# A change to a kernel

A Trainium2 kernel in Tile. Each change is traced through the code before it is run; then its result is given, and at the end why.

## The inputs

From the reference program:

~~~python
D_MODEL = 1024
BATCH = 1
SEQ = 1024
DEPTH = 1
DEC_BATCH = 8
DEC_SEQ = 8
PAST_LEN = 4096
PAGE_SIZE = 128
HEAD_DIM = 64
ATTN_W = D_MODEL // 2
CONV_W = D_MODEL // 4
POOL_W = D_MODEL - ATTN_W - CONV_W
MIX_W = ATTN_W + CONV_W + POOL_W
N_Q_HEADS = ATTN_W // HEAD_DIM
N_KV_HEADS = 2
Q_PER_KV = N_Q_HEADS // N_KV_HEADS
KV_W = N_KV_HEADS * HEAD_DIM
N_BRANCH = 3
CONV_HEADS = CONV_W // HEAD_DIM
CONV_K = 3
CONV_BUF = CONV_K - 1
POOL_WINDOWS = (2, 4, 8, 16)
POOL_GROUPS = len(POOL_WINDOWS)
POOL_GW = POOL_W // POOL_GROUPS
POOL_BUF = max(POOL_WINDOWS) - 1
CMP_BLOCK = 32
CMP_STRIDE = 16
SLC_BLOCK = 64
N_SLC = 16
WINDOW = 512
SLC_QBLOCK = 64
WIN_QBLOCK = 128
FFN_HIDDEN = -(-(8 * D_MODEL) // (3 * 256)) * 256
IN_WIDTHS = (ATTN_W,) + (KV_W,) * 6 + (N_Q_HEADS * N_BRANCH,) + (CONV_W,) * 3 + (POOL_W,)
IN_W = sum(IN_WIDTHS)
IN_SPLITS = tuple(np.cumsum(IN_WIDTHS)[:-1].tolist())
EPS = 1e-6
NEG = -1e30
FORCE = 1e4
ATTN_SCALE = HEAD_DIM ** -0.5
~~~

The reference program's inputs, by name, type and shape:

~~~text
x_prompt: float32 [1, 1024, 1024]
x_sample: float32 [8, 8, 1024]
cache_nsa_kv: float32 [1, 320, 128, 4, 2, 64]
state_win_kv: float32 [1, 8, 512, 2, 2, 64]
state_conv: float32 [1, 8, 2, 256]
state_pool: float32 [1, 8, 15, 256]
page_table: int32 [8, 32]
c_prompt: float32 [1, 1024]
c_sample: float32 [8, 1024]
norm_mix: float32 [1, 1024]
norm_ffn: float32 [1, 1024]
w_ada: float32 [1, 1024, 6144]
b_ada: float32 [1, 6144]
w_in: float32 [1, 1024, 2328]
w_out: float32 [1, 1024, 1024]
q_norm: float32 [1, 64]
k_norm: float32 [1, 3, 64]
cmp_pe: float32 [1, 2, 32, 64]
cmp_w1: float32 [1, 2, 2048, 64]
cmp_w2: float32 [1, 2, 64, 64]
conv_w: float32 [1, 3, 256]
conv_bias: float32 [1, 256]
pool_w: float32 [1, 4, 64, 64]
pool_scale: float32 [1, 256]
w_up: float32 [1, 1024, 5632]
w_down: float32 [1, 2816, 1024]
~~~

## The kernel

This version passes the check below. Parts that the changes do not touch are left out, as marked.

~~~python
from contextlib import ExitStack
import concourse.bass as bass
import concourse.tile as tile
from concourse import mybir
from concourse._compat import with_exitstack
F32 = mybir.dt.float32
F32R = mybir.dt.float32r
BF16 = mybir.dt.bfloat16
I32 = mybir.dt.int32
AF = mybir.ActivationFunctionType
OP = mybir.AluOpType
AX = mybir.AxisListType
PSUM = bass.MemoryType.PSUM
DRAM = bass.MemoryType.DRAM
P = 128
D = 1024
KT = D // P
SEQ = 1024
NB = 8
NT = 8
NS = NB * NT
T = SEQ + NS
# ... lines 23 to 36 left out
NEG = -1e30
FORCE = 1e4
MARGIN = 1.2
AHEAD = 2000
# ... lines 41 to 47 stand in the diff
ORDER = ["q0", "q1", "q2", "q3", "ks", "kw", "kc", "vc", "cg0", "ch0", "bg0", "cg1", "ch1", "bg1", "p0", "p1"]
OUT_SHAPES = {
    "yT": (P, KT, T),
    "kcvcT": (P, 2, T),
# ... lines 52 to 59 left out
class Kernel:
    def __init__(self, ctx, tc, ins, outs):
# ... lines 62 to 64 left out
        self.table = None
        self.tasks = []
    def use(self, eng, cost, ready=0.0, table=None):
        if table is not None and table != self.table:
            self.table = table
            cost += 1.3
        self.t[eng] = max(self.t[eng], ready) + cost
        return self.t[eng]
    def spawn(self, prio, gen):
        self.tasks.append([prio if callable(prio) else lambda: prio, 0.0, gen])
    def run(self, *tasks):
        for prio, gen in tasks:
# ... lines 77 to 83 stand in the diff
            try:
                task[1] = next(task[2]) or 0.0
            except StopIteration:
                self.tasks.remove(task)
    def hold(self, test):
        n = 0
        while not test():
            n += 1
            assert n < 100000
            yield self.t["pe"] + 0.25
# ... lines 94 to 138 left out
    def combine(self, out, a, b, op, n, ready=0.0, eng=None):
        cost = {"dve": 0.06 + n * 0.00107, "pool": 0.06 + n * 0.0023}
        if eng is None:
            eng = min(cost, key=lambda e: max(self.t[e], ready) + cost[e])
# ... lines 143 to 157 left out
    def pool(self, name, side="right", **kw):
        return self.tc.tile_pool(name=name, bufs=1, side=side, reuse_waits="tile", **kw)
    def constants(self):
        nc, i = self.nc, self.i
        c = self.ctx.enter_context(self.pool("const", "left"))
        self.c = c
        self.dram = self.ctx.enter_context(self.tc.tile_pool(name="dram", bufs=1, space=DRAM))
# ... lines 165 to 168 left out
        self.pt = c.tile([1, NB * PAGES], I32, name="pt")
# ... lines 170 to 186 left out
        self.w2 = load("w2", [P, 64])
# ... lines 188 to 202 left out
    def pool_counts(self):
        nc, c = self.nc, self.c
        with self.pool("ctmp") as tp:
            pc = tp.tile([P, 16], F32, name="pc")
            nc.gpsimd.iota(pc, pattern=[[1, 16]], base=1, channel_multiplier=0, allow_small_or_imprecise_dtypes=True)
            pm = tp.tile([P, 2, 16], F32, name="pm")
# ... lines 209 to 212 left out
    def masks(self, c):
        nc = self.nc
        with self.pool("ctmp") as tp:
            z = tp.tile([P, P], F32, name="z")
            nc.gpsimd.memset(z, 0.0)
            def mask(out, n, pattern, base, cm, op):
                m = tp.tile([P, P], F32, name="m", bufs=3)
# ... lines 220 to 222 left out
            self.m_slc = c.tile([P, SEQ], BF16, name="m_slc")
            nc.gpsimd.memset(self.m_slc, 0.0)
            mask(self.m_slc[:, SEQ - P:], P, [[-1, P]], 0, 1, OP.is_ge)
# ... lines 226 to 228 left out
            nc.vector.tensor_copy(self.m_edge[:, 4 * P:], self.m_slc[:, SEQ - P:])
            self.m_cmp = c.tile([P, 63], BF16, name="m_cmp")
            nc.gpsimd.memset(self.m_cmp, 0.0)
            mask(self.m_cmp[:, 55:], 8, [[-16, 8]], -15, 1, OP.is_ge)
            self.rowok = c.tile([P, 1], F32, name="rowok")
# ... lines 234 to 266 stand in the diff
        w = tp.tile([P, 8], F32, name="w")
        nc.gpsimd.iota(w, pattern=[[1, 8]], base=0, channel_multiplier=0, allow_small_or_imprecise_dtypes=True)
        self.m_win = c.tile([P, 512], BF16, name="m_win")
# ... lines 270 to 276 stand in the diff
        nc.vector.tensor_scalar(self.sel.rearrange("a p r -> a (p r)"), si.rearrange("a p b g t -> a (p b g t)"),
                                0.0, None, op0=OP.is_equal)
        hi = tp.tile([P, 8], F32, name="hi")
        for b2 in range(2):
            nc.gpsimd.iota(hi[64 * b2:64 * b2 + 64], pattern=[[-8, 8]], base=0, channel_multiplier=1,
                           allow_small_or_imprecise_dtypes=True)
        hg = tp.tile([P, 8], F32, name="hg")
# ... lines 284 to 286 left out
    def square_sum(self, pool, ss, x, k, n, ready, width=384, eng="dve"):
# ... lines 288 to 290 left out
        r = self.use("act", 0.09 + n * 0.00084, ready, table="silu")
# ... lines 292 to 294 left out
    def ordered(self, eng, f):
        with self.tc.issue_after(self.order[eng].ins) if eng in self.order else ExitStack():
            self.order[eng] = f()
        return self.order[eng]
    def front(self, h, np_, ap, tp):
# ... lines 300 to 304 left out
        X = lambda dst, src: self.ordered("sp", lambda: nc.sync.dma_start(dst, src))
        w = [tp.tile([P, KT, 280], F32R, name="wt_" + z) for z in ("hi", "lo")]
# ... lines 307 to 309 left out
        A(self.sc, ct, AF.Silu)
        x = [tp.tile([P, KT, 384], F32, name="x0"),
# ... lines 312 to 316 left out
        work = lambda: np_.tile([P, 384], F32, name="n_t", bufs=2)
        size = [384, 384, SEQ - CHUNKS[2][0]]
# ... lines 319 to 348 left out
        def square(c, k):
            n = CHUNKS[c][1]
            t = ss if k == 0 else work()[:, :n]
# ... lines 352 to 361 left out
        def sums(c):
# ... lines 363 to 365 left out
            A(rt[c], m[:, 0:3], AF.Sqrt, bias=self.eps[:, 0:1])
# ... lines 367 to 381 left out
        def hi2(c, k):
            A(h[c][0][:, k, :size[c]], x[c][:, k, :size[c]], AF.Identity, bias=sh[:, k, 0:1])
# ... lines 384 to 393 left out
        def out(j, acc):
            r = rt[j // 3][:, j % 3:j % 3 + 1]
            A(self.vt[:, j, 0:256], acc[:, 0:256], AF.Copy, scale=r)
            A(self.gates[:, j, :], acc[:, 256:280], AF.Copy, scale=r)
# ... lines 398 to 426 left out
        for k in range(KT):
            A(w[0][:, k], raw[k // 4][:, k % 4], AF.Copy, scale=s[:, k, 0:1])
# ... lines 429 to 465 left out
        v = x[2][:, :, SEQ - CHUNKS[2][0]:]
# ... lines 467 to 491 left out
        part = work()[:, 0:280]
# ... lines 493 to 496 left out
        A(self.vt[64:128, 8, 0:256], acc[64:128, 0:256], AF.Copy)
# ... lines 498 to 507 left out
        for d, a, n in ((self.vt, 0, 256), (self.gates, 256, 24)):
            V("scalar_tensor_tensor", d[:, 0:8], m[:, None, a:a + n].to_broadcast([P, 8, n]), float(D // 32), d[:, 0:8],
              op0=OP.mult, op1=OP.add)
        nc.gpsimd.dma_start(self.o["vtok"][0:8].rearrange("j p f -> p j f"), self.vt[:, 0:8])
        nc.gpsimd.dma_start(self.o["vtok"][8, 64:128], self.vt[64:128, 8])
        A(self.gates, self.gates, AF.Sigmoid)
        self.table = "sigmoid"
    def compress_setup(self, pool):
# ... lines 516 to 530 left out
        self.give("b", self.use("dve", 0.1, self.t["pe"]))
        self.pec = self.c.tile([P, 1], F32, name="pec")
        pv = pool.tile([P, 1], F32, name="pe_v")
        nc.vector.tensor_copy(pv[0:64], pa[64:128, 1:2])
# ... lines 535 to 540 stand in the diff
    def gather(self, dst, name, b, p0, n, share=0):
        nc = self.nc
        E = mybir.EngineType
        for eng, et, a, m in ((nc.sync, E.SP, 0, n - share), (nc.gpsimd, E.Pool, n - share, share)):
            if m:
                _, regs = nc.values_load_multi_w_load_instructions(
                    self.pt[0:1, b * PAGES + p0 + a:b * PAGES + p0 + a + m], engines=[et], min_val=0,
                    max_val=NPOOL - 1, skip_runtime_bounds_check_because="page tables hold page numbers of the pool")
# ... lines 549 to 556 left out
    def compress(self, pool, batches, ahead):
        nc = self.nc
        last = batches[-1] * 4 + 3 + ahead
        yield from self.hold(lambda: self.tok_last)
        if not self.compressing:
            self.compressing = True
            yield from self.hold(lambda: self.w_load)
            yield from self.compress_setup(pool)
        for b in batches:
            yield from self.hold(lambda: self.post_free)
            self.post_free = False
            vt = self.pair256(0)
            pre = self.pair256(1)
            nc.vector.memset(pre[:, :, 255:256], 0.0)
            for half in range(2):
                uv = (yield from self.bank_of("S")).rearrange("p (v n) -> p v n", v=2)
                for q in range(2):
# ... lines 574 to 578 left out
                    with self.tc.issue_after(self.tok_last.ins) if i < 2 else ExitStack():
# ... lines 580 to 587 left out
                r = self.compress_evac(uv, vt, pre, half)
            self.spawn(0, self.compress_post(pool, b, vt, pre, r))
# ... lines 590 to 592 left out
    def compress_evac(self, uv, vt, pre, half, n=16):
# ... lines 594 to 596 left out
        vg = vt.rearrange("p g (n c) -> p g n c", c=8)[:, :, dst]
        nc.scalar.activation(vg[0:64], src[64:128, 0], AF.Copy)
        nc.scalar.activation(vg[64:128], src[0:64, 1], AF.Copy)
        pg = pre.rearrange("p g (n c) -> p g n c", c=8)[:, :, dst]
# ... lines 601 to 605 left out
    def compress_prompt(self, pool):
        nc = self.nc
        yield from self.hold(lambda: self.cmp_done == EARLY)
        raw = self.stream_tile()
        dst = raw.rearrange("p n (v k g c) -> p v g n k c", v=2, k=KT, g=2)
        src = self.kcv[:, :, 0:SEQ].rearrange("p v (n c k q) -> p v q n k c", n=8, c=8, k=KT)
# ... lines 612 to 617 left out
        yield from self.hold(lambda: self.post_free)
        self.post_free = False
        vt = self.pair256(0)
        pre = self.pair256(1)
        uv = (yield from self.bank_of("S")).rearrange("p (v n) -> p v n", v=2)
        rv = raw.rearrange("p n (v k c) -> p v k n c", v=2, k=KT)
        for kv in range(2):
            for k in range(KT):
                self.mm(uv[:, kv, 0:P], self.w1[:, kv * KT + k, :], rv[:, kv, k], k == 0, k == KT - 1)
        r = self.compress_evac(uv[:, :, 0:P], vt, pre, 0, 8)
# ... lines 628 to 637 stand in the diff
        o = []
        for t in self.cmp_tags:
            o.append((yield from self.bank_of(t)))
        for kv in range(2):
            s = slice(64 * kv, 64 * kv + 64)
            for g in range(2):
                self.mm(o[kv][64 * g:64 * g + 64, 0:w], self.w2[s, :], vt[s, g, 0:w], True, True)
# ... lines 645 to 658 left out
        if b is None:
            self.tr(m[0:w, 256:256 + P], vc)
            nc.vector.tensor_copy(self.vcp, m[0:w, 256:256 + P])
            key, f = self.kcp, lambda a: a
        else:
# ... lines 664 to 667 left out
            key, f = kv[:, :, 0:P], lambda a: a.rearrange("p (h c) -> p h c", h=2)
        self.use("dve", 0.35, self.t["pe"])
        nc.scalar.activation(sq, m[:, 0:w], AF.Sqrt, bias=self.eps[:, 0:1])
        r = self.use("act", 0.4, self.t["pe"], table="sqrt")
        self.give(self.cmp_tags[0], r)
        nc.vector.reciprocal(sq, sq)
        nc.vector.scalar_tensor_tensor(key, f(ko), self.kgain[:, 0:1], f(sq), op0=OP.mult, op1=OP.mult)
# ... lines 675 to 680 left out
    def weights(self, pool, srcs, bufs=2, raw_bufs=2, lo_eng="dve"):
        nc = self.nc
        st = {"l": 0, "s": 0, "g": 0, "raw": {}, "hl": {}}
# ... lines 684 to 719 left out
    def head_norm(self, pool, out, acc, n, gain, tag="b", done=None):
        nc = self.nc
        with self.tc.high_priority(offset=AHEAD):
# ... lines 723 to 726 left out
        with self.tc.high_priority(offset=AHEAD):
            self.last_mean = self.mm(m[:, :n], self.mean_h, sq[:, :n], True, True)
            self.last_sqrt = nc.scalar.activation(sq[:, :n], m[:, :n], AF.Sqrt, bias=self.eps[:, 0:1])
            r = self.use("act", 0.09 + n * 0.00084, self.t["pe"], table="sqrt")
# ... lines 731 to 737 left out
    def conv_steps(self, pool, j):
        nc = self.nc
        u = pool.tile([P, 2 + SEQ], F32, name="u")
# ... lines 741 to 751 left out
        def ch_(ch, acc):
            c0, n = CHUNKS[ch]
            np_ = min(n, SEQ - c0)
# ... lines 755 to 765 left out
            if ch == 2:
                nc.gpsimd.dma_start(self.o["convP"][:, j], u[:, SEQ:SEQ + 2])
# ... lines 768 to 774 left out
    def pooling_steps(self, pool, j):
# ... lines 776 to 781 left out
        L = 15 + SEQ
        E = L + NB * 23
        e = pool.tile([P, E], F32, name="pe_x")
# ... lines 785 to 787 left out
        def step(ch, acc):
            c0, n = CHUNKS[ch]
            np_ = min(n, SEQ - c0)
# ... lines 791 to 794 left out
            if ch == 2:
                self.spawn(0, finish(r))
        def finish(r):
            nc.gpsimd.dma_start(self.o["poolP"][:, j], e[:, SEQ:SEQ + 15])
            nc.gpsimd.dma_start(self.o["poolS"][:, j], es[:, :, 8:23])
            s = pool.tile([P, E], F32, name="pe_s")
            s2 = pool.tile([P, E], F32, name="pe_s2")
            def double(dst, src, sh, rows):
                nc.vector.tensor_tensor(dst[rows, sh:], src[rows, sh:], src[rows, :E - sh], op=OP.add)
# ... lines 804 to 823 left out
            for c0, n in CHUNKS:
                m = self.bank()
                np_ = min(n, SEQ - c0)
# ... lines 827 to 829 left out
                y = pool.tile([P, 384], F32, name="py")
                nc.scalar.activation(y[:, :n], m[:, :n], AF.Copy, scale=self.poolsc[:, j:j + 1])
# ... lines 832 to 835 left out
    def input_projection(self, h):
        nc = self.nc
        zp_ = self.pool("zout", "left")
        zp = zp_.__enter__()
        self.vt = zp.tile([P, 9, 256], F32, name="vt_")
# ... lines 841 to 843 left out
        norm_, ada_, tok_ = self.pool("norm"), self.pool("ada"), self.pool("tok", "left")
# ... lines 845 to 851 left out
        zq_ = self.pool("zq", "left")
# ... lines 853 to 855 left out
        self.ada2 = self.pool("ada2", "left")
        self.ada_pool = self.ada2.__enter__()
        with self.pool("z", "left") as z:
            load, split, get = self.weights(z, [self.i["win"][ORDER.index(n)] for n in order], raw_bufs=2, bufs=2)
            def tiles(names, step):
                for nm in names:
                    w = get()
                    load()
                    for ch, (c0, n) in enumerate(CHUNKS):
                        yield max(w[2], max(self.h_at[ch]))
                        if nm in PINNED:
                            heads = self.heads
                            acc = self.project(w, h, ch, n, None, range(KT // 2))
                            yield from self.hold(lambda: self.heads > heads)
# ... lines 870 to 879 left out
            def qk(nm, ch, acc, c0, n):
# ... lines 881 to 886 left out
                self.spawn(0, self.head_norm(hn, out, acc, n, gain, done=done))
# ... lines 888 to 901 left out
            self.spawn(0.6, self.up_weights_ahead())
            self.spawn(0.5, self.late_ada())
# ... lines 904 to 906 left out
            self.spawn(lambda: 0.9 if self.octets <= PACE * (self.z_steps - z0) else 1.5, self.compress_more())
# ... lines 908 to 913 left out
            with self.pool("pooling") as pl:
                self.pooled = 0
                for j, names in ((0, ["ks"]), (1, ["kw"])):
# ... lines 917 to 919 left out
                    yield from self.hold(lambda: self.pooled > j)
            yield from self.hold(lambda: self.formed == AHEAD_W)
            yield from tiles(["q0", "q1", "q2", "q3"], qk)
            yield from self.hold(lambda: self.prompt_at and self.heads == 18 and 5 in self.ada_at)
            hn_.__exit__(None, None, None)
        self.ada2.__exit__(None, None, None)
    def up_weights_ahead(self):
# ... lines 927 to 930 left out
        slot = 0
        for j in range(AHEAD_W):
            yield from self.hold(lambda: self.z_steps >= UNIT_STEPS[j])
# ... lines 934 to 1000 left out
    def key_stacks(self):
        nc = self.nc
        for j in range(2):
            kh, kl = self.K[j]
            for a, n, src in ((64, SEQ, self.ksw[:, j, 0:SEQ]), (0, 64, self.kcp)):
                self.stacks_at = self.split(kh[:, a:a + n], kl[:, a:a + n], src, n, eng="pool" if j else "dve")
                yield max(self.t["dve"], self.t["act"]) - 1.0
    def prompt_attention(self, pool):
        units = [(j, half, br) for j in range(8) for half in range(2) for br in ("slc", "win")]
        self.acc = None
        yield self.stacks_at
        for u, (j, half, br) in enumerate(units):
# ... lines 1013 to 1019 stand in the diff
        self.qs = [pool.tile([P, 4, P], F32R, name=x, bufs=2) for x in ("qh", "ql")]
        self.split(*self.qs, self.q[:, :, j * P:(j + 1) * P], 512)
    def scores(self, pool, u, j, half, br):
        nc, qs = self.nc, self.qs
# ... lines 1024 to 1028 left out
        if br == "slc":
            kj, off = 0, (0 if j < 7 else 64)
            seg = [(1, 64 - off, ns)] + ([(0, 0, nc_)] if j < 7 else [])
            lo, hi, mask, m0 = off, 64 + ns, self.m_slc, SEQ - ns - 64
        else:
# ... lines 1034 to 1036 left out
            mask, m0 = (self.m_edge, -64 - w0) if j >= 4 else (self.m_slc, SEQ - ns - 64)
# ... lines 1038 to 1042 left out
            if a == 0:
                parts.append((1, 0, 0, nc_, zc))
            banks.append(([(a, 0, b - a)], parts))
        if br == "win" and j == 7:
# ... lines 1047 to 1058 stand in the diff
                for g in range(2):
                    S.append((yield from self.bank_of("S")))
                def score(g, a, p0, n, z):
                    s = slice(64 * g, 64 * g + 64)
                    return self.mm(S[g][:, p0:p0 + n], qs[z == 2][s, r], K[z == 1][s, a:a + n], z == 0, z == 2)
                self.together([lambda v=(g, *piece, z): score(*v) for piece in pieces for z in range(3) for g in (1, 0)])
                for g in range(2):
                    t[g] = self.t["pe"] + 0.1
                    for (y, col, p0, n, mk) in parts:
                        z = x if y == 0 else 0
                        self.last_evac = nc.vector.tensor_tensor_reduce(out=Pt[:, 2 * g + hl, col:col + n], in0=S[g][:, p0:p0 + n], in1=mk,
                                                       scale=-1.0, scalar=3e38, op0=OP.add, op1=OP.min,
# ... lines 1071 to 1076 left out
            for y, (b, col, n) in enumerate(seg):
                sy = st[:, :, y]
                for g in range(2):
                    Ps = Pt[:, 2 * g + hl, col:col + n]
                    nc.scalar.activation(Ps, Ps, AF.Exp, scale=-1.0, bias=sy[:, g, 0:1], accum_out=sy[:, g, 1:2])
                    ta = self.use("act", 0.14 + n * 0.00042, t[g] + 0.1, table="exp")
# ... lines 1083 to 1088 left out
                for g in range(2):
                    Ps = Pt[:, 2 * g + hl, col:col + n]
# ... lines 1091 to 1096 left out
        self.spawn(0, self.values(pool, u, j, half, br, Pt, seg, ready + 1.2))
    def values(self, pool, u, j, half, br, Pt, seg, ready):
        nc = self.nc
        w0 = max(0, j - 4)
        tiles = []
        for (b, col, n) in seg:
            if b == 0:
                tiles.append((col, n, [self.vcp[0:n, 64 * g:64 * g + 64] for g in range(2)]))
            else:
                for t in range(n // P):
                    kt = t + (w0 if b == 2 else 0)
                    vo = 0 if b == 1 else P
                    tiles.append((col + t * P, P, [self.vt[:, kt, vo + 64 * g:vo + 64 * g + 64] for g in range(2)]))
        yield ready
        yield from self.hold(lambda: self.v_done == u)
        if br == "slc":
# ... lines 1113 to 1116 left out
        def pv():
            pt, _, some = q.pop(0)
            self.together([lambda x=x, n=n, v=v, col=col, g=g: self.mm(
                A[64 * g:64 * g + 64, 0:256], v[g], pt[:n, x, 2 * g:2 * g + 2],
                br == "slc" and col == tiles[0][0], br == "win" and col == last)
                for x, (col, n, v) in enumerate(some) for g in range(2)])
        full = [v for v in tiles if v[1] == P]
        for some in [full[x:x + 2] for x in range(0, len(full), 2)] + [[v] for v in tiles if v[1] < P]:
            pt = pool.tile([P, 2, 4, P], F32, name="pt", bufs=2)
            k, n = len(some), some[0][1]
            if n < P:
                tr = yield from self.bank_of("S")
                self.together([lambda h=h: self.tr(tr[:n, h * P:(h + 1) * P], Pt[:, h, some[0][0]:some[0][0] + n])
# ... lines 1130 to 1132 left out
            else:
# ... lines 1134 to 1136 left out
                self.together([lambda x=x, h=h, z=z: self.tr(
                    tr[z][:, 256 * x + 64 * h:256 * x + 64 * h + 64],
                    Pt[64 * z:64 * z + 64, h, some[x][0]:some[x][0] + P], self.ident[64 * z:64 * z + 64, 64 * z:64 * z + 64])
# ... lines 1140 to 1152 left out
        if br == "win":
# ... lines 1154 to 1157 left out
        self.v_done = u + 1
    def sample_setup(self, pool):
# ... lines 1160 to 1162 left out
        for g in range(2):
            s = slice(64 * g, 64 * g + 64)
            nc.vector.tensor_copy(
                self.qb[s].rearrange("p b (g r t) -> p g b r t", g=2, r=4)[:, g],
                self.q[s, :, SEQ:].rearrange("p r (b t) -> p b r t", t=NT))
        self.kn = pool.tile([P, 2, 64], F32, name="kn")
        nc.vector.tensor_copy(self.kn, self.ksw[:, :, SEQ:])
# ... lines 1170 to 1172 left out
    def sample_select(self, pool, p, st):
# ... lines 1174 to 1177 left out
        st.update(part=part, nm=nm, den=den)
        kv = []
        yield from self.hold(lambda: self.cmp_done >= 2 * p + 2 and self.selected == p)
        for b2 in range(2):
            t = pool.tile([P, 2, 256], F32, name="kvc", bufs=2)
# ... lines 1183 to 1185 left out
        S = yield from self.bank_of("S")
# ... lines 1187 to 1193 left out
        pc = pool.tile([P, 257], F32, name="pc")
        nc.vector.memset(pc[:, 0:1], 0.0)
        nc.vector.memset(pc[:, 256:257], 0.0)
        nc.scalar.activation(pc[:, 1:256], S[:, 0:NCMP], AF.Exp, bias=m0[:, 0:1], accum_out=m0[:, 1:2])
        sn = pool.tile([P, 2, 64], F32, name="sn", bufs=2)
        for j, x in enumerate((8, 10)):
            nc.vector.tensor_tensor_reduce(out=sn[:, j], in0=S2[:, 64 * j:64 * j + 64], in1=self.m_new[:, p],
                                           scale=-1.0, scalar=3e38, op0=OP.add, op1=OP.min, accum_out=nm[:, x:x + 1])
        for j, x in enumerate((8, 10)):
            nc.scalar.activation(sn[:, j], sn[:, j], AF.Exp, scale=-1.0, bias=nm[:, x:x + 1], accum_out=den[:, x:x + 1])
# ... lines 1204 to 1210 left out
        self.give("S", self.use("act", 1.0, self.t["pe"], table="exp"))
# ... lines 1212 to 1228 left out
        bias = pool.tile([P, 65], F32, name="bias", bufs=2)
        nc.vector.tensor_scalar(bias, sc, 0.0, NEG, op0=OP.is_ge, op1=OP.mult)
        st["bias"] = bias
# ... lines 1232 to 1256 left out
        for j in range(2):
            for b2 in range(2):
                r = self.rows(b2)
                self.mm(o[r, j * P:(j + 1) * P], ct[64:128, 2 + j, r], self.vt[64:128, 8, j * P:(j + 1) * P], True, True)
# ... lines 1261 to 1263 left out
    def sample_load(self, pool):
# ... lines 1265 to 1267 left out
        while self.unit_next < 36:
            fit = [x for x in self.unit_free if self.unit_next < LATE_UNITS or x == "unit"]
# ... lines 1270 to 1286 left out
    def sample_attention(self, pool):
        nc = self.nc
        self.loads = {}
        self.unit_free = ["unit"] * 2
        self.stream_left = True
        self.unit_next = 0
        self.sample_load(pool)
        sts = [{} for _ in range(4)]
        self.spawn(1, self.sample_select(pool, 0, sts[0]))
        for u in range(36):
            p, x = divmod(u, 9)
            st = sts[p]
            if x == 0 and p < 3:
                if p > 0:
                    yield from self.hold(lambda: self.combined >= p)
                self.spawn(1, self.sample_select(pool, p + 1, sts[p + 1]))
            yield from self.hold(lambda: "at" in st and u in self.loads and self.u_done >= u - 1)
            kv, at, src = self.loads.pop(u)
            yield max(at, st["at"])
            S = yield from self.bank_of("S")
            for b2 in range(2):
                self.mm(S[self.rows(b2), 0:512], self.qb[:, 2 * p + b2], kv[:, b2, :, 0:P], True, True)
            e = pool.tile([P, 512], F32, name="e", bufs=2)
            nx = x if x < 8 else 9
            v = lambda a: a.rearrange("p (j k) -> p j k", k=64)
            if x < 8:
                i1 = st["bias"][:, 8 * x:8 * x + 8][:, :, None].to_broadcast([P, 8, 64])
                nc.vector.tensor_tensor_reduce(out=v(e), in0=v(S[:, 0:512]), in1=i1, scale=-1.0, scalar=3e38,
                                               op0=OP.add, op1=OP.min, accum_out=st["nm"][:, nx:nx + 1])
            else:
                nc.vector.tensor_tensor_reduce(out=e, in0=S[:, 0:512], in1=self.m_win, scale=-1.0, scalar=3e38,
                                               op0=OP.add, op1=OP.min, accum_out=st["nm"][:, nx:nx + 1])
            t = self.use("dve", 0.63, self.t["pe"] + 0.1)
            self.give("S", t)
            nc.scalar.activation(e, e, AF.Exp, scale=-1.0, bias=st["nm"][:, nx:nx + 1],
                                 accum_out=st["den"][:, nx:nx + 1])
            t = self.use("act", 0.36, t + 0.1, table="exp")
            self.spawn(2, self.sample_values(pool, u, st, kv, e, nx, t + 0.2, src))
            yield 0.0
    def sample_values(self, pool, u, st, kv, e, nx, ready, src):
# ... lines 1327 to 1342 left out
        self.u_done += 1
        if u % 9 == 8:
            yield from self.hold(lambda: self.u_done >= u + 1)
# ... lines 1346 to 1348 left out
    def sample_combine(self, pool, st, p, br):
# ... lines 1350 to 1354 left out
        n = len(br)
        x0 = 1 if br[0][0] else 0
        for x, (a, b) in enumerate(br):
            nc.vector.tensor_reduce(ds_[:, x:x + 1], nm[:, a:b], axis=AX.X, op=OP.min)
        for x, (a, b) in enumerate(br):
            nc.scalar.activation(w[:, a:b], nm[:, a:b], AF.Exp, scale=-1.0, bias=ds_[:, x:x + 1])
        lo, hi = br[0][0], br[-1][1]
        nc.vector.tensor_tensor(dd[:, lo:hi], w[:, lo:hi], den[:, lo:hi], op=OP.mult)
        for x, (a, b) in enumerate(br):
# ... lines 1364 to 1366 left out
        for x, (a, b) in enumerate(br):
# ... lines 1368 to 1380 left out
    def sample_store(self, p, tr, o, mo):
# ... lines 1382 to 1386 left out
                mo[s].rearrange("p r b t -> p b r t"),
                tr[s, 0:P].rearrange("p (b g r t) -> p g b r t", b=2, g=2, r=4)[:, g])
        self.use("dve", 0.4, self.t["pe"])
        (nc.sync if p < 3 else nc.gpsimd).dma_start(self.mix_d[:, 0:4, SEQ + 16 * p:SEQ + 16 * p + 16],
# ... lines 1391 to 1396 stand in the diff
        with self.tc.issue_after(self.last_scale.ins):
# ... lines 1398 to 1416 stand in the diff
        self.mix0 = []
        for k in range(0, KT, 2):
            t = self.pair()
            self.nc.sync.dma_start(t, self.mix_d[:, k:k + 2, 0:HALF])
            self.mix0.append((0, k, t, self.use("dma", 0.8, self.t["pe"]) + 2.2))
    def residual(self, out, acc, m, c0, n, gate, x, pool):
        nc = self.nc
        np_ = min(n, SEQ - c0)
# ... lines 1425 to 1434 left out
        return self.base.tile([P, 2, HALF], F32, name=f"pair{x}")
# ... lines 1436 to 1451 left out
    def output_projection(self, wp, pool, nt, x1, opened):
# ... lines 1453 to 1463 left out
        def split():
            if raw:
                t, at = raw.pop(0)
                with self.tc.issue_after(self.mix_hi.ins) if self.mix_hi else ExitStack():
                    ws.append([self.piece(wp, self.halves(t[:, x * 512:x * 512 + 512]), at, None) for x in range(2)])
        order = [(c, k) for c in range(1, 4) for k in range(0, KT, 2)]
        def fetch():
            if order:
                c, k = order.pop(0)
                t = self.pair()
                with self.tc.issue_after(self.last_hi.ins) if c > 1 else ExitStack():
                    (nc.scalar if c > 1 else nc.gpsimd).dma_start(t, self.mix_d[:, k:k + 2, c * HALF:c * HALF + HALF])
                mx.append((c, k, t, self.use("dma", 0.8, self.t["pe"]) + 2.2))
        def mix(n=1):
            for _ in range(n):
                c, k0, t, at = mx.pop(0)
                with self.tc.issue_after(self.w_hi.ins) if c else ExitStack():
# ... lines 1481 to 1499 left out
        def x_load(n):
            for c, k in xq[:n]:
                dst, src = x1["load"](c, k)
                with self.tc.issue_after(self.last_hi.ins) if c else ExitStack():
# ... lines 1504 to 1506 left out
        for cs in groups:
            ss = {c: nt.tile([P, HALF], F32, name="n_ss", bufs=2) for c in cs}
            for m in range(KT):
                w = ws.pop(0)
                load()
                for c in cs:
# ... lines 1513 to 1531 left out
                    if m == KT - 1:
                        self.spawn(0, self.late_norm(nt, c, x1, ss[c], r + 1.0))
# ... lines 1534 to 1537 left out
    def late_norm(self, nt, ch, x1, ss, ready):
        nc = self.nc
        c0, n = QUARTERS[ch]
        np_ = min(n, SEQ - c0)
        yield ready
        yield from self.hold(lambda: ch < 2 or self.products >= 3 * (ch - 2) + 1)
# ... lines 1544 to 1546 left out
        nc.scalar.activation(rs, m[:, :n], AF.Sqrt, bias=self.eps[:, 0:1])
        r = self.use("act", 0.4, self.t["pe"], table="sqrt")
# ... lines 1549 to 1552 left out
        for x in range(KT):
# ... lines 1554 to 1562 left out
            nc.scalar.activation(t[:, :np_], t[:, :np_], AF.Identity, scale=s[:, k, 0:1], bias=sh[:, k, 0:1])
# ... lines 1564 to 1575 left out
        at = [self.h2_at[2 * p + c, i + 4 * h] for h in range(2) for c in range(2)]
# ... lines 1577 to 1617 left out
    def up(self, fp, j, p, W, H, step):
# ... lines 1619 to 1622 left out
        for y, x in enumerate(PRODUCTS):
            key = {4: "b", 5: "c", 2: "b", 1: "a", 3: "c", 7: "a", 6: "c"}[x]
            first = key not in bank
            yield max(W[y][2], self.op_at[p] if y == 0 else 0.0)
            if first:
                bank[key] = self.bank()
            acc = bank[key][:, :HALF]
# ... lines 1630 to 1648 left out
            elif x == 3:
                s1 = g[:, 1]
                nc.scalar.activation(s1, acc, AF.Silu)
# ... lines 1652 to 1760 left out
    def down_plan(self):
# ... lines 1762 to 1776 left out
        def form(x, e):
# ... lines 1778 to 1785 left out
            for z in range(q):
# ... lines 1787 to 1796 left out
                if x == 7:
                    self.nc.scalar.activation(hi, w, AF.Copy, scale=-1.0)
# ... lines 1799 to 1854 left out
        for at, c, h in ((1, 0, 0), (6, 2, 0), (38, 1, 0), (40, 3, 0), (58, 1, 1), (60, 3, 1), (82, 0, 1), (84, 2, 1)):
            add(at, lambda c, h: self.x1_back(c, h), c, h)
        jobs.sort(key=lambda v: v[0])
        self.d_jobs = jobs
    def x1_back(self, c, h):
        n = min(HALF, SEQ - c * HALF)
# ... lines 1861 to 1865 left out
    def down_run(self, dp):
# ... lines 1867 to 1873 left out
        n3 = SEQ - 3 * HALF
# ... lines 1875 to 1891 left out
        for f, (x, p) in enumerate(self.d_phases):
            key = "xyyyyzz"[(2, 1, 6, 7, 4, 5, 3).index(x)], p
            new = x in (2, 1, 5)
            if new:
                bank[key] = [self.bank() for _ in range(4)]
            last = f == len(self.d_phases) - 1
            def product(i, k):
                w, g = self.d_w[x, k], self.d_g[f, k]
                c = slice(P * i, P * i + P)
                self.mm3(bank[key][i][:, :HALF], (w[0][:, c], w[1][:, c]), g, new and k == 0, k == 10, not new)
# ... lines 1902 to 1908 left out
            for k in range(11):
# ... lines 1910 to 1913 left out
                if f == 1 and k == 5:
                    nc.gpsimd.memset(x2[3][:, :, n3:], 0.0)
                    nc.scalar.dma_start(xs, self.x1_d[:, :, SEQ:])
# ... lines 1917 to 1919 left out
    def tail(self):
# ... lines 1921 to 1926 left out
        wt_ = self.pool("wts", "left")
# ... lines 1928 to 1946 left out
        def first_pair():
            yield from self.hold(lambda: self.n2_done >= 2)
# ... lines 1949 to 1952 left out
        self.spawn(0.5, first_pair())
        with self.pool("out", "left") as op:
            yield from self.output_projection(wp, op, nt, x1, None)
        f_ = self.pool("ffn", "left")
        fp = f_.__enter__()
        p1_ = []
        def second_pair():
            yield from self.hold(lambda: self.n2_done >= 4 and state["p0"])
            for i in range(4):
                p1_.append(self.pool(f"p1{i}", "left"))
# ... lines 1963 to 1966 left out
            p1_.append(self.pool("gs", "left"))
            self.gs = p1_[-1].__enter__()
            state["p1"] = True
        self.spawn(0.5, second_pair())
        self.down_plan()
        opened = []
        def close():
            p0_.__exit__(None, None, None)
            opened.append(self.pool("down_g"))
            self.dg = opened[0].__enter__()
# ... lines 1977 to 1988 left out
        with self.pool("down", "left") as dp:
            yield from self.down_run(dp)
        opened[0].__exit__(None, None, None)
        wt_.__exit__(None, None, None)
# ... lines 1993 to 2003 stand in the diff
        self.raw = {}
        self.octets = self.z_steps = 0
        self.cmp_done = self.heads = self.v_done = self.u_done = 0
# ... lines 2007 to 2009 left out
        self.base = self.ctx.enter_context(self.pool("base", "left"))
# ... lines 2011 to 2013 left out
        st_ = self.pool("stream", "left")
        self.stream = st_.__enter__()
        cp_ = self.pool("cmp", "left")
# ... lines 2017 to 2033 left out
        early = lambda: 0.9 if self.octets * 30 < EARLY * 4 * self.z_steps else 2
        self.run((1, self.input_projection(h)), (early, self.compress(cp, range(EARLY), 1)))
        hp_.__exit__(None, None, None)
        self.psum_phase("ps_s", {"S": 6, "a": 2})
# ... lines 2038 to 2049 stand in the diff
        self.g_r = self.dram.tile([P, 2, 7, 2, HALF], F32, name="g_r")
        self.hidden = {}
        self.gs = None
        self.forming = []
# ... lines 2054 to 2058 left out
def decoder_step(ctx: ExitStack, tc: tile.TileContext, ins, outs):
    Kernel(ctx, tc, ins, outs).build()
def layout(inp):
# ... lines 2062 to 2079 left out
    tiles = [np.concatenate([hq[r], hq[4 + r]], 1) for r in range(4)]
# ... lines 2081 to 2106 left out
    d["w2"] = c(f["cmp_w2"][0].reshape(P, 64))
# ... lines 2108 to 2126 left out
def unlayout(r):
# ... lines 2128 to 2132 left out
    vt = np.concatenate([r["vtok"][:8].reshape(SEQ, 256), r["vtok"][8, 64:]], 0)
    kv = np.stack([kcvc[:, 0], kcvc[:, 1], kskw[:, 0], vt[:, :P]], 1).reshape(T, 4, 2, 64)
    win = np.stack([kskw[:, 1], vt[:, P:]], 1).reshape(T, 2, 2, 64)
# ... lines 2136 to 2138 left out
    ws = np.concatenate([old, win[SEQ:].reshape(NB, NT, 2, 2, 64)], 1)
    conv_s = r["convS"].transpose(2, 3, 1, 0).reshape(NB, 2, 256)
    pool_s = r["poolS"].transpose(2, 3, 1, 0).reshape(NB, 15, 256)
    return (
        c(y[:SEQ][None]),
        c(y[SEQ:].reshape(NB, NT, D)),
        c(kv[:SEQ][None, None]),
        c(kv[SEQ:].reshape(NB, NT, 4, 2, 64)[None]),
        c(win[SEQ - 512:SEQ][None, None]),
# ... lines 2148 to 2169 left out
~~~

## The check

Each version is built for the chip and then run in the instruction-level simulator with its race detector on. The run must end, and the outputs must be finite and agree with the reference within bounds. A version can fail by a data race, a semaphore race, a deadlock, NaN or inf, wrong values, a read of memory that it has not written, or a refusal by the build. The simulator fills memory that was never written with NaN and refuses most reads of bytes that still belong to an earlier tile. Tile gives a tile its slot at its first write; tiles of one tag take their slots in the order in which the code first writes them, while other ready work may be reordered; a deadlock over slots is found when the kernel is built. The race detector takes semaphore waits and drains, with what follows from them, as order. Queue order serves between TensorE's matmuls and transposes, except in the row-tile case below; on another engine it does not order a compute instruction's write after an earlier compute instruction's read, whatever the distance. It also counts as data races, when nothing orders them, two engines on one PSUM bank and 32-partition quadrant, reads included; two matmuls from different row tiles of one tiling mode into one bank and quadrant; and two Pool instructions in which different Q7 cores both read or both write the same 16 partitions, the cores being counted from each operand's start partition. A wait on an engine's compute instruction covers its earlier compute instructions. Most reads of SBUF or PSUM bytes last written under another tensor's name are refused, padding included.

## Change 1, to the kernel above

~~~diff
--- before.py
+++ after.py
@@ -41,7 +41,7 @@
 EARLY = 3
 PACE = 0.5
 UNIT_STEPS = (1, 12, 21)
-LATE_UNITS = 33
+LATE_UNITS = 34
 PINNED = ("q3",)
 BRANCHES = ((0, 9), (9, 11))
 EPS = 1e-6
@@ -77,7 +77,7 @@
             self.spawn(prio, gen)
         while self.tasks:
             now = self.t["pe"]
-            task = min((x for x in self.tasks if x[1] + MARGIN <= now), key=lambda x: x[0](), default=None)
+            task = min((x for x in self.tasks if x[1] + self.margin <= now), key=lambda x: x[0](), default=None)
             if task is None:
                 task = min(self.tasks, key=lambda x: x[1])
                 self.t["pe"] = max(now, task[1])
@@ -234,33 +234,34 @@
             nc.gpsimd.memset(self.rowok, 1.0)
             nc.gpsimd.affine_select(out=self.rowok, in_=self.rowok, compare_op=OP.is_ge, fill=0.0, base=-31,
                                     pattern=[[0, 1]], channel_multiplier=1)
-    def constants3(self, c):
+    def constants3(self, c, work):
         nc = self.nc
         tp = c
+        wide = lambda n, dt=F32: work.tile([P, 512], F32, name="e", bufs=2)[:, 0:n].bitcast(dt)
         ti = tp.tile([P, 1], I32, name="ti")
         nc.gpsimd.iota(ti, pattern=[[0, 1]], base=0, channel_multiplier=1)
         t7 = tp.tile([P, 1], I32, name="t7")
         nc.vector.tensor_scalar(t7, ti, 7, None, op0=OP.bitwise_and)
         tv = tp.tile([P, 1], F32, name="tv")
         nc.vector.tensor_copy(tv, t7)
-        di = tp.tile([P, P], I32, name="di")
+        di = wide(P, I32)
         nc.gpsimd.iota(di, pattern=[[1, P]], base=P, channel_multiplier=-1)
-        d7 = tp.tile([P, P], I32, name="d7")
+        d7 = di
         nc.vector.tensor_scalar(d7, di, 7, None, op0=OP.bitwise_and)
-        eq = tp.tile([P, P], F32, name="eq")
+        eq = wide(P)
         nc.vector.tensor_scalar(eq, d7, 0.0, None, op0=OP.is_equal)
         self.rsum = c.tile([P, P], F32, name="rsum")
         nc.gpsimd.memset(self.rsum, 0.0)
         for q in range(4):
             s = slice(32 * q, 32 * q + 32)
             nc.vector.tensor_copy(self.rsum[s, s], eq[s, s])
-        a = tp.tile([P, 4, 64], F32, name="a")
+        a = wide(256).rearrange("p (j k) -> p j k", k=64)
         for b2 in range(2):
             nc.gpsimd.iota(a[64 * b2:64 * b2 + 64], pattern=[[-16, 4], [1, 64]], base=-8 * b2,
                            channel_multiplier=0, allow_small_or_imprecise_dtypes=True)
-        ge = tp.tile([P, 4, 64], F32, name="ge")
+        ge = wide(256).rearrange("p (j k) -> p j k", k=64)
         nc.vector.tensor_scalar(ge, a, 0.0, None, op0=OP.is_ge)
-        ok = tp.tile([P, 4, 64], F32, name="ok")
+        ok = ge
         nc.vector.scalar_tensor_tensor(ok, a, tv[:, 0:1], ge, op0=OP.is_le, op1=OP.mult)
         self.m_new = c.tile([P, 4, 64], F32, name="m_new")
         nc.vector.tensor_scalar(self.m_new, ok, -1.0, 1e30, op0=OP.add, op1=OP.mult)
@@ -270,7 +271,7 @@
         nc.gpsimd.memset(self.m_win, 0.0)
         nc.vector.tensor_scalar(self.m_win[:, 0:8], w, tv[:, 0:1], NEG, op0=OP.is_le, op1=OP.mult)
         self.sel = c.tile([P, 4, P], F32, name="sel")
-        si = tp.tile([P, 4, 2, 8, 8], F32, name="si")
+        si = wide(512).rearrange("p (a b g t) -> p a b g t", a=4, b=2, g=8)
         for p in range(4):
             nc.gpsimd.iota(si[:, p], pattern=[[-8, 2], [0, 8], [-1, 8]], base=-64 - 16 * p,
                            channel_multiplier=1, allow_small_or_imprecise_dtypes=True)
@@ -535,6 +536,7 @@
         nc.vector.tensor_copy(pv[64:128], pa[0:64, 3:4])
         nc.vector.tensor_tensor(self.pec[0:64], pa[0:64, 0:1], pv[0:64], op=OP.add)
         nc.vector.tensor_tensor(self.pec[64:128], pa[64:128, 2:3], pv[64:128], op=OP.add)
+        nc.vector.tensor_scalar(self.w2, self.w2, 0.5, None, op0=OP.mult)
         self.cmp_d = self.dram.tile([NB, P, 2, 256], F32, name="cmp_d")
     def stream_tile(self):
         return self.stream.tile([P, 8, 256], F32, name="stream", bufs=3)
@@ -628,10 +630,12 @@
         self.spawn(0, self.compress_post(pool, None, vt, pre, r, 64))
     def compress_post(self, pool, b, vt, pre, r, w=256):
         nc = self.nc
-        nc.vector.tensor_tensor(pre[:, :, 0:w - 1], pre[:, :, 0:w - 1], vt[:, :, 1:w], op=OP.add)
+        nc.vector.scalar_tensor_tensor(pre[:, :, 0:w - 1], pre[:, :, 0:w - 1], self.pec[:, 0:1], vt[:, :, 1:w], op0=OP.add, op1=OP.add)
         r = self.use("dve", 0.1 + w * 0.0023, r)
-        nc.scalar.activation(vt[:, :, 0:w], pre[:, :, 0:w], AF.Silu, bias=self.pec[:, 0:1])
-        r = self.use("act", 0.2 + w * 0.002, r, table="silu") + 0.2
+        nc.scalar.activation(vt[:, :, 0:w], pre[:, :, 0:w], AF.Tanh, scale=0.5)
+        r = self.use("act", 0.2 + w * 0.002, r, table="exp") + 0.1
+        nc.vector.scalar_tensor_tensor(vt[:, :, 0:w], vt[:, :, 0:w], 1.0, pre[:, :, 0:w], op0=OP.add, op1=OP.mult)
+        r = self.use("dve", 0.1 + w * 0.0023, r) + 0.1
         if b is None:
             nc.vector.memset(vt[:, :, w - 1:w], 0.0)
         yield r
@@ -1013,7 +1017,7 @@
             if half == 0 and br == "slc":
                 if j:
                     self.query_parts(self.query_pool, j)
-            yield from self.hold(lambda: self.v_done >= u - 1)
+            yield from self.hold(lambda: self.v_done >= u - 2)
             yield from self.scores(pool, u, j, half, br)
     def query_parts(self, pool, j):
         self.query_pool = pool
@@ -1047,12 +1051,12 @@
             n = cut[-1] - cut[-2]
             banks[-1][0].append((0, n, 64))
             banks[-1][1].append((1, nw, n, nc_, zc))
-        Pt = pool.tile([P, 4, SEQ], F32, name="P", bufs=2)
+        Pt = pool.tile([P, 4, SEQ], F32, name="P", bufs=2) if br == "slc" else pool.tile([P, 4, 704], F32, name="Pw")
         ready = 0.0
         K = self.K[kj]
         for hl in range(2):
             r = 2 * half + hl
-            st = pool.tile([P, 2, 2, 4], F32, name="st", bufs=6)
+            st = pool.tile([P, 2, 2, 4], F32, name="st", bufs=8)
             t = [0.0, 0.0]
             for x, (pieces, parts) in enumerate(banks):
                 S = []
@@ -1391,6 +1395,7 @@
                                                     mo.rearrange("p r b t -> p r (b t)"))
     def attention(self, ap, kp_, opened):
         yield from self.key_stacks()
+        self.margin = 2.4
         self.query_parts(ap, 0)
         self.masks(ap)
         self.use("dve", 1.0)
@@ -1398,19 +1403,20 @@
             self.sample_setup(ap)
         kp_.__exit__(None, None, None)
         pp = opened.enter_context(self.pool("prompt"))
-        self.spawn(lambda: 1.8 + 1.0 * self.v_done / 32, self.prompt_attention(pp))
+        self.spawn(lambda: 1.75 + 1.0 * self.v_done / 32, self.prompt_attention(pp))
         yield from self.hold(lambda: self.scored)
+        yield from self.hold(lambda: self.sp)
         with self.tc.issue_after(self.first_evac.ins):
-            self.constants3(ap)
+            self.constants3(ap, self.sp)
         self.use("dve", 3.2)
         self.constants_done = True
     def sample(self, opened, cp, batches):
         share = lambda: 1.9 + 0.4 * (self.cmp_done - EARLY) / (NB - EARLY)
         self.spawn(share, self.compress(cp, batches, 0))
-        sp = opened.enter_context(self.pool("samp", "left"))
+        self.sp = sp = opened.enter_context(self.pool("samp", "left"))
         yield from self.hold(lambda: self.constants_done)
         yield self.t["dve"]
-        self.spawn(lambda: 2.0 + 1.1 * self.u_done / 36, self.sample_attention(sp))
+        self.spawn(lambda: 2.1 + 1.1 * self.u_done / 36, self.sample_attention(sp))
         self.spawn(1.95, self.first_mix())
     def first_mix(self):
         yield from self.hold(lambda: self.cmp_done == NB and self.v_done >= 14)
@@ -1993,11 +1999,13 @@
     def build(self):
         nc = self.nc
         self.ada_at = {}
+        self.margin = MARGIN
         self.h_at = [[0.0] * KT for _ in CHUNKS]
         self.s_free = [0.0, 0.0]
         self.stacks_at = self.prompt_at = None
         self.combined = 0
         self.scored = self.constants_done = False
+        self.sp = None
         self.n2_done = 0
         self.psum_phase("ps_a", {"S": 2, "b": 6})
         self.cmp_tags = ("b", "b")
@@ -2038,12 +2046,14 @@
         self.cmp_tags = ("S", "a")
         with self.pool("att", "left") as ap:
             self.K = [[ap.tile([P, 64 + SEQ], F32R, name=f"k{x}{j}") for x in "hl"] for j in range(2)]
-            with ExitStack() as opened:
+            E = mybir.EngineType
+            with ExitStack() as opened, self.tc.manual_schedule(engines={E.PE}):
                 self.run((0, self.attention(ap, kp_, opened)), (3, self.sample(opened, cp, range(EARLY, NB))))
         for p in self.zout:
             p.__exit__(None, None, None)
         cp_.__exit__(None, None, None)
         st_.__exit__(None, None, None)
+        self.margin = MARGIN
         self.psum_phase("ps_f", {"b": 8})
         self.x1_d = self.dram.tile([P, KT, T], F32, name="x1_d")
         self.g_d = self.dram.tile([P, 2, 7, NH // 2, 2, HALF], F32, name="g_d")
~~~

### Trace

1. The hunks, in order.
   - `LATE_UNITS` goes from 33 to 34; it filters sample unit loads.
   - `run` uses `self.margin` instead of `MARGIN`.
   - `constants3(c, work)`: `di`/`d7`, `eq`, `a`, `ge`/`ok` and `si` become views of tag `e` ([P,512] F32, bufs=2) in the sample pool.
   - `compress_setup` halves `self.w2` in place.
   - `compress_post` replaces Silu by add, Tanh, and add-multiply on `pre` and `vt`.
   - The prompt gate goes from `u - 1` to `u - 2`.
   - `Pt` splits into tag `P` (bufs=2) and tag `Pw` ([P,4,704], one slot); `st` goes from 6 to 8 slots.
   - `attention` sets the margin to 2.4, changes a priority and holds for `self.sp`.
   - `sample` publishes `self.sp` and changes a priority.
   - `build` initialises and resets the margin and `sp`, and wraps the attention run in `manual_schedule(engines={E.PE})`.

2. Initialisation. `self.margin = MARGIN` and `self.sp = None` stand in `build` before any `self.run`. The margin becomes 2.4 in `attention` and is reset after the pools close. No name is read unset.

3. Can the hold on `self.sp` starve? `attention` waits for `sp`, and `sample` waits for `constants_done`. `sample` enters the pool before its own hold, so the circle is open: `spawn`, `enter_context`, then hold. The priority-3 task has start time 0.0 and is chosen once better tasks are not ready or have ended. `attention` yields `pe + 0.25`, so under margin 2.4 it does not occupy every choice. This closes.

4. The `e` slots in `constants3`. Tile 1 = `di` (slot 0), tile 2 = `eq` (slot 1), tile 3 = `a`, tile 4 = `ge`, tile 5 = `si`.
   - `a` needs a slot from `di`, whose last reader is the `is_equal` into `eq`, earlier in the code.
   - `ge` needs `eq` released; its last readers are the four copies into `rsum`, also earlier.
   - `si` needs `a` released; its last reader is the `ok` instruction, earlier.
   - The later attention tile `e` needs `ge` and `si` released. `sample_attention` is spawned only after `constants_done`, so those reads are already written.
   
   No reader of an old tile comes after the first write that replaces it.

5. Bytes and views in `constants3`.
   - `di` writes 128 int32 columns and reads the same 128.
   - `a` is written by both 64-partition iotas before `ge` reads all 256 columns.
   - `si` fills four blocks of 128, which is 512.
   - `ok = ge` is elementwise in place at identical addresses, as is `d7 = di`. The Trainium skill warns of partial overlap in 2-port modes; a full coincidence has each element's write at its own read address.
   - The bitcast keeps 4-byte elements.

6. Is the new activation the same function? silu(x) = x·(1 + tanh(x/2))/2. `pre` becomes pre + pec + shifted vt; `AF.Tanh, scale=0.5` gives the tanh; `(vt + 1) * pre` gives 2·silu; `w2` carries 0.5. The halving runs once because `if not self.compressing` guards `compress_setup`. `compress_prompt` holds for `cmp_done == EARLY`, after that setup, so every use sees the halved weight. `pec` is written in the same setup before any post step.

7. The last column. For w = 256, the add covers columns 0 to 254. The code zeroes column 255 of `pre` before evacuation; whether evacuation rewrites it is in left-out lines. If it stays zero, Tanh gives 0 and (0 + 1)·0 = 0, where before it held silu(pec). The sample exponent reads `S[:, 0:NCMP]` into `pc[:, 1:256]`, 255 columns, so column 255 is not consumed there. The key norm adds `eps` before the square root, so it is finite. For w = 64, `vt` column 63 is zeroed after the last op and before the matmul, as before.

8. Legality of the new ops. `pre`, `vt` and `pec` are SBUF from partition 0, so both DVE tensor inputs share a start quadrant, and `pec` is a [P,1] scalar. The Trainium skill lists tanh in the exp set, which matches `table="exp"`.

9. Width of `Pw`. A window unit holds at most five key tiles, 640 columns; at j = 7 the compressed segment, at most 64 wide, sits at `nw`, ending within 704. The slice unit at j = 7 has 1024 columns, and at j = 6 has 896 plus a compressed part of at most 64. Each fits its tile.

10. Space. `Pw` adds 4·704·4 = 11264 bytes. The removed scratch is 3·512 + 3·1024 + 2048 = 6656 bytes, and `st` adds 2·64. Growth is about 4.7 KB per partition. The total cannot be formed from the printed lines.

11. Does the gate match the slots? `v_done >= u - 2` lets units u, u-1 and u-2 be open.
    - With u a slice unit, the open ones are P, Pw, P: two `P` slots and one `Pw`, sufficient.
    - With u a window unit, they are Pw, P, Pw: two window tiles for one slot. Unit 3 may reach its evacuation into `Pw` while `values` of unit 1 still has transposes to write in the code.

    The evacuation then waits for transposes that follow on the TensorE queue, which is now in code order.

12. Is that a cycle? Score matmuls fill `S` banks without `Pw`; only their evacuation waits. The transposes need free `S` banks out of 6.
    - For j ≤ 3 a window is at most 512 columns, which the bank width allows as one bank per g: 2 banks per hl, 4 in all. Two banks remain for `tr[z]`, and unit u+1 cannot start until `values(u - 2)` ends. No cycle.
    - For j ≥ 4 a window has at least two bank pieces, 8 `S` tiles in all. Six of them written before the last transposes would close a cycle.

13. How likely is that order? `values` has priority 0 against 1.75 or more, and all of `scores(u - 1)`, itself with many yields, lies between. The order follows from the cost model, whose `bank_of` and `give` bodies are left out. A short overlap only stalls; six blocked banks are needed. This stays open as possible, not certain.

14. PSUM and race side. The accumulation `A` is still serialised by `v_done == u`. Tile generates the semaphores and tracks bank overlap, and row tiles keep their banks (`S[g]`, `tr[z]`), unchanged. The 8 `st` slots cover the six of three open units. Sample tags keep their `u_done` and `combined` gates.

15. Weighing. The arithmetic, `e` rotation, widths and initialisation close. The riskiest new access is the evacuation into the single `Pw` slot. For short windows the six `S` banks close it; for long windows it rests on `values` running at priority 0 ahead of `scores(u)`. The forecast is a pass, with a slot deadlock as the main alternative.

Verdict before the run: it passes the check (chance of passing: 64 in 100).

### Result

The version deadlocked.

~~~text
DeadlockException: Deadlock detected!
Tile pc_8637 (needed by I-8638, InstMemset from kernel.py::1199) is waiting for a slot of tag 'pc' (without tag= or offset=, a tile's tag is its name) of pool 'samp' (bufs=1); all of that tag's slots are held by pc_7375.
Tile kvc_8578 (needed by I-8579, InstDMACopy from kernel.py::1187) is waiting for a slot of tag 'kvc' (without tag= or offset=, a tile's tag is its name) of pool 'samp' (bufs=2); all of that tag's slots are held by kvc_7226, kvc_7228.
Tile qh_7977 (needed by I-7979, InstActivation from kernel.py::146) is waiting for a slot of tag 'qh' (without tag= or offset=, a tile's tag is its name) of pool 'att' (bufs=2); all of that tag's slots are held by qh_6379, qh_7176.
Tile pair2_6674 (needed by I-6675, InstDMACopy from kernel.py::1426) is waiting for a slot of tag 'pair2' (without tag= or offset=, a tile's tag is its name) of pool 'base' (bufs=1); all of that tag's slots are held by pair2_6539.
Tile Pw_6564 (needed by I-6574, InstCustomDveAnt from kernel.py::1073) is waiting for a slot of tag 'Pw' (without tag= or offset=, a tile's tag is its name) of pool 'prompt' (bufs=1); all of that tag's slots are held by Pw_6228.
Tile bank_6643 (needed by I-6644, InstMatmult from kernel.py::119) is waiting for a slot of tag 'S' of pool 'ps_s' (bufs=6); all of that tag's slots are held by bank_6566, bank_6567, bank_6576, bank_6577, bank_6594, bank_6595.
Tile unit_6688 (needed by I-6689, InstDMACopy from kernel.py::1287) is waiting for a slot of tag 'unit' (without tag= or offset=, a tile's tag is its name) of pool 'samp' (bufs=2); all of that tag's slots are held by unit_6319, unit_6616.
If the tiles on a line above must be live at the same time, raise bufs= for their tag or give some of them another tag.
  line 2176, in kernel: with _tile.TileContext(nc, schedule_with_timeline_sim=True) as tc:
~~~

## Trying a fix

Steps 11 and 12 found it: `v_done >= u - 2` admits a second window. `Pw_6564` waits for `Pw_6228`; six unevacuated banks, `bank_6566` to `bank_6595`, leave none for `bank_6643`. Window units need `u - 1`; a second `Pw` costs 11264 bytes in an unprinted total.

~~~diff
--- before.py
+++ after.py
@@ -1018,5 +1018,5 @@
                 if j:
                     self.query_parts(self.query_pool, j)
-            yield from self.hold(lambda: self.v_done >= u - 2)
+            yield from self.hold(lambda: self.v_done >= u - (2 if br == "slc" else 1))
             yield from self.scores(pool, u, j, half, br)
     def query_parts(self, pool, j):
~~~

A window unit now starts only after the code has written every transpose of unit u-2, so TensorE can release the `Pw` slot before the new scores. Slice units keep the wider gate and two `P` slots, whose holder is unit u-4. Space is unchanged. The remaining risk is a fault that the deadlock hid, such as the fixed TensorE order against the sample tiles, or a wrong value. Chance of passing: 75 in 100.

The patched version passed the check.

The run confirms that the narrower gate for window units clears the deadlock; the patched version was not run on a chip. It cures the fault, and gives up the start of a window unit while the values of unit u-2 are open. Slice units keep `u - 2`. The message says the banks are held, not that they are "unevacuated", which is a likely reading. Nor does it name the unit that `bank_6643` belongs to, and line 119 is left out.

## Why change 1 failed

The rule is Tile's slot rule: a tile whose tag has no free slot waits for the holder's last accessor, so that accessor must be able to run without anything that the waiting unit holds. Before the change, `v_done >= u - 1` left only units u and u-1 open, both on tag `P` with `bufs=2`, and a new tile replaced that of u-2, whose value instructions were already written.

On a chip. The build stops while the instructions are being ordered, so no program exists and nothing reaches a chip.

The trace in hindsight. Step 13 went wrong. Steps 11 and 12 had two window tiles on one slot and the cycle at six banks, but step 13 set it aside because "`values` has priority 0 against 1.75 or more". Priority was taken for order. `run` takes the minimum only over tasks with `x[1] + self.margin <= now`, and the margin is now 2.4. `values` also starts with `yield ready` and `hold(lambda: self.v_done == u)`, so it waits for the preceding unit's values too. For a window unit, only the gate puts values(u-2) before scores(u) with certainty, and the changed gate no longer demanded it.

The gate and the slot count were printed: three open units, and `Pw` without `bufs`, which the message shows as `bufs=1`. Step 15 leaned on the same priority claim. Step 11's "in code order" should have raised the risk, since a blocked matmul holds back the later ones.

The recounts hold: 3·512 + 3·1024 + 2048 = 6656, and growth of 11264 + 128 - 6656 = 4736 bytes. The message names neither `e` nor `st`. The patched version keeps `manual_schedule`, the margin of 2.4, the Tanh form and the split of `Pt`, and passes with them.

To carry over. When a gate lets one more unit run ahead, count the live tiles of each tag against its `bufs`. If a unit can fill the shared PSUM banks while waiting for a slot whose release needs those banks, give the tag the slots that the gate admits or add a gate that forces the release first; a task priority is not such a gate.
